# A change to a kernel

A Trainium2 kernel in Tile. Each change is traced through the code before it is run; then its result is given, and at the end why.

## The inputs

From the reference program:

~~~python
D_MODEL = 1024
BATCH = 1
SEQ = 2048
DEPTH = 1
HEAD_DIM = 64
N_HEADS = D_MODEL // HEAD_DIM
N_SB_HEADS = N_HEADS // 2
N_CA_HEADS = N_HEADS - N_SB_HEADS
D_SB = N_SB_HEADS * HEAD_DIM
D_CA = N_CA_HEADS * HEAD_DIM
D_IN = 3 * D_SB + 3 * D_CA
D_FF = 4 * D_MODEL
CHUNK = 64
LEFT_CHUNKS = 8
BAND = (LEFT_CHUNKS + 1) * CHUNK
REL_CLIP = 128
N_REL = 2 * REL_CLIP + 1
Q_BLOCK = 128
EPS = 1e-6
NEG_INF = -1e30
kernel_name = "hybrid_stickbreak_chunkrel_adaln_encoder"
_drawn_inputs = setup_inputs
def setup_inputs(seed: int = 0) -> dict:
    key = jax.random.key(seed)
    ks = jax.random.split(key, 16)
    f32 = jnp.float32
    x = jax.random.normal(ks[0], (BATCH, SEQ, D_MODEL), f32)
    c = jax.random.normal(ks[1], (BATCH, D_MODEL), f32)
    g_norm1 = 1.0 + 0.01 * jax.random.normal(ks[2], (DEPTH, D_MODEL), f32)
    w_in = jax.random.normal(ks[3], (DEPTH, D_MODEL, D_IN), f32) * D_MODEL ** -0.5
    g_q = 1.0 + 0.01 * jax.random.normal(ks[4], (DEPTH, HEAD_DIM), f32)
    g_k = 1.0 + 0.01 * jax.random.normal(ks[5], (DEPTH, HEAD_DIM), f32)
    rel_bias = 0.1 * jax.random.normal(ks[6], (DEPTH, N_CA_HEADS, N_REL), f32)
    w_o = jax.random.normal(ks[7], (DEPTH, D_MODEL, D_MODEL), f32) * D_MODEL ** -0.5
    g_norm2 = 1.0 + 0.01 * jax.random.normal(ks[8], (DEPTH, D_MODEL), f32)
    w1 = jax.random.normal(ks[9], (DEPTH, D_MODEL, D_FF), f32) * D_MODEL ** -0.5
    w2 = jax.random.normal(ks[10], (DEPTH, D_FF, D_MODEL), f32) * D_FF ** -0.5
    w_ada = jax.random.normal(ks[11], (DEPTH, D_MODEL, 6 * D_MODEL), f32) * (0.5 * D_MODEL ** -0.5)
    b_ada = 0.01 * jax.random.normal(ks[12], (DEPTH, 6 * D_MODEL), f32)
    return {"x": x, "c": c, "g_norm1": g_norm1, "w_in": w_in, "g_q": g_q, "g_k": g_k,
            "rel_bias": rel_bias, "w_o": w_o, "g_norm2": g_norm2, "w1": w1, "w2": w2,
            "w_ada": w_ada, "b_ada": b_ada}
def setup_inputs(seed=0):
    import zlib
    import numpy as np
    out = dict(_drawn_inputs(seed))
    spreads = {}
    factors = {'g_norm1': 8.0, 'g_q': 8.0, 'g_k': 8.0, 'rel_bias': 8.0, 'g_norm2': 8.0, 'b_ada': 3.443}
    for name, (base, spread) in spreads.items():
        noise = np.random.default_rng([zlib.crc32(name.encode()), seed]).standard_normal(out[name].shape)
        drawn = base * np.exp(spread * noise) if base else spread * noise
        out[name] = __import__('jax').numpy.asarray(drawn.astype(out[name].dtype))
    for name, factor in factors.items():
        out[name] = (out[name] * factor).astype(out[name].dtype)
    return out
~~~

## The kernel

This version passes the check below. Parts that the changes do not touch are left out, as marked.

~~~python
from contextlib import ExitStack
from itertools import product
import concourse.bass as bass
import concourse.tile as tile
from concourse import mybir
from concourse.masks import make_identity
from concourse._compat import with_exitstack
F32 = mybir.dt.float32
F32R = mybir.dt.float32r
BF16 = mybir.dt.bfloat16
AF = mybir.ActivationFunctionType
ALU = mybir.AluOpType
AX = mybir.AxisListType
PSUM = bass.MemoryType.PSUM
DRAM = bass.MemoryType.DRAM
P = 128
S = 2048
D = 1024
HD = 64
NH = 8
DFF = 4096
KT = D // P
TB = 512
NTB = S // TB
CW = 256
# ... lines 26 to 28 left out
    def __init__(self, tc, eng):
        self.tc, self.eng = tc, eng
# ... lines 31 to 34 left out
    def __init__(self, *homes):
        self.homes = list(homes)
    def tile(self, shape, dtype, tag, name):
        pl, tag, bufs = self.homes.pop(0)
        self.homes.append((pl, tag, bufs))
        return pl.tile(shape, dtype, tag=tag, name=name, bufs=bufs)
class Later:
    def __init__(self):
        self.jobs = []
    def add(self, ticks, job):
        self.jobs.append([ticks, job])
# ... lines 46 to 56 left out
def encoder_kernel(ctx, tc, xT, c, g1, g2, w_in, w_rest, gqk, bias, w_o, w1, w2, w_ada, b_ada, out):
    nc = tc.nc
    act, dve, pool, sp = nc.scalar, nc.vector, nc.gpsimd, nc.sync
# ... lines 60 to 62 left out
    cpool = ctx.enter_context(tc.tile_pool(name="cpool", bufs=1))
    dram = ctx.enter_context(tc.tile_pool(name="dram", bufs=1, space=DRAM))
    rp = ctx.enter_context(tc.tile_pool(name="rp", bufs=2))
    rows = {}
    ring = ctx.enter_context(tc.tile_pool(name="ring", bufs=3))
# ... lines 68 to 73 left out
    hxp = hx.enter_context(tc.tile_pool(name="hxp", bufs=KT))
    def scratch(name, shape, *counts):
        return {i: dram.tile(shape, F32, name=name + "_".join(map(str, i))) for i in product(*map(range, counts))}
# ... lines 77 to 80 left out
    scr_x = scratch("scr_x", [P, TB], NTB, KT)
# ... lines 82 to 98 left out
    mod = cpool.tile([P, 6 * KT], F32, name="mod")
    aff = cpool.tile([P, 2, KT], F32, name="aff")
# ... lines 101 to 106 left out
    later = Later()
    def split(hi, lo, src, lo_eng=None):
        act.copy(hi, src)
        (lo_eng or dve).tensor_tensor(lo, src, hi.bitcast(F32), op=ALU.subtract)
# ... lines 111 to 117 left out
    def norm_sums(pl, src, tg, eng=None, square=None):
# ... lines 119 to 129 left out
        pv = pp.tile([P, TB], F32, tag="ps", name=f"pv{tg}")
# ... lines 131 to 146 left out
    def norm_rstd(pl, pp, acc, tg, meanwhile=None):
# ... lines 148 to 152 left out
        pr = pp.tile([P, TB], F32, tag="ps", name=f"pr{tg}")
# ... lines 154 to 160 left out
        act.activation(x, x, AF.Identity, scale=a, bias=b)
        act.copy(hi, x)
        return lambda: dve.tensor_tensor(lo, x, hi.bitcast(F32), op=ALU.subtract) and None
    def mm3(ps, st_hi, st_lo, mv_hi, mv_lo, first, last, more=False):
        pe.matmul(ps, st_hi, mv_hi, start=first, stop=False, skip_group_check=more)
        pe.matmul(ps, st_hi, mv_lo, start=False, stop=False, skip_group_check=more)
        pe.matmul(ps, st_lo, mv_hi, start=False, stop=last, skip_group_check=more)
    def store_qk(kind, ca, ps, st, pair, tb, g=None):
# ... lines 169 to 173 left out
        at = (ca, tb, pair)
# ... lines 175 to 179 left out
    def load_residual(g, n, pl):
        xr = temp(f"xr{g}_{n}") if drain else pl.tile([P, TB], F32, tag="xr", name=f"xr{g}_{n}")
        sp.dma_start(xr, xT[n * P : (n + 1) * P, g * TB : (g + 1) * TB])
        return xr
    CAQK, VALS = (6, 8), (4, 10)
    WT = 9
    pa, er = ctx.enter_context(ExitStack()), ctx.enter_context(ExitStack())
    if True:
        xp = er.enter_context(tc.tile_pool(name="xp", bufs=KT + 2, side="right"))
        adaw = er.enter_context(tc.tile_pool(name="adaw", bufs=4, side="right"))
        hp = er.enter_context(tc.tile_pool(name="hp", bufs=1, side="right"))
# ... lines 191 to 195 left out
        ppc = er.enter_context(tc.tile_pool(name="ppC", bufs=1, space=PSUM))
# ... lines 197 to 199 left out
        cs = ppc.tile([P, D], F32, name="cs")
# ... lines 201 to 212 left out
        raws, wts, free = {}, {}, [WT]
# ... lines 214 to 216 left out
                raws[key, 0] = ring.tile([P, KT, CW], F32, tag="r8", name=f"wr{key[0]}_{p}")
                src = w_in[p]
            else:
                raws[key, m] = ring.tile([P, KT // 2, TB], F32, tag="r8", name=f"wr{key[0]}_{p}_{m}")
# ... lines 221 to 264 left out
                    ps = pp.tile([P, TB], F32, tag="ps", name=f"pq{nm}_{n}")
# ... lines 266 to 281 left out
                ps = pp.tile([P, TB], F32, tag="ps", name=f"pt{nm}_{tt}")
# ... lines 283 to 314 left out
                def scale(tt=tt, ps=ps, y=y):
                    q = stp.tile([P, TB], F32, tag="qh", name=f"qh{nm}_{tt}", bufs=6)
                    qh.append(q)
                    dve.tensor_tensor(
                        q.rearrange("p (h d) -> p h d", d=HD), ps.rearrange("p (h d) -> p h d", d=HD),
                        y.unsqueeze(2).to_broadcast([P, NH, HD]), op=ALU.mult,
                    )
# ... lines 322 to 324 left out
                        pt = pq.tile([P, TB], F32, tag="ps", name=f"px{nm}_{n}")
# ... lines 326 to 353 left out
        loads = [(key, m) for key in keys for m in range(1 if key[1] < 4 else 2)]
# ... lines 355 to 358 left out
        def load_x(tb, q=None):
# ... lines 360 to 364 left out
        def start_norm(tb, wait, more):
            tg = f"a{tb}"
            acc = norm_sums(np_, lambda k: xts[tb][k], tg)
            def second():
                dg = norm_rstd(np_, pq, acc, tg)
                def third():
                    r = norm_spread(pq, dg, tg)
                    for k, x in enumerate(xts[tb]):
                        dve.scalar_tensor_tensor(x, x, aff[:, 0, k : k + 1], r, op0=ALU.mult, op1=ALU.mult)
                norms.add(more, third)
            norms.add(wait, second)
# ... lines 376 to 383 left out
        whole = {}
# ... lines 385 to 393 left out
        idle = pq.tile([P, TB], F32, tag="ps", name="idle")
# ... lines 395 to 404 left out
                wraw.append(ring.tile([P, 2, 3, CW], F32, tag="r8", name=f"wf{k}"))
# ... lines 406 to 425 left out
        wide = hp.tile([P, KT, 2, 2, CW], F32R, tag="hp", name="wide")
        w2s = [four(w_tile(f"first_{m}")) for m in range(4)]
# ... lines 428 to 443 left out
        pss = [b.tile([P, TB], F32, tag="ps", name=f"pq{p}_3_{n}") for b, (p, n) in zip((pp, pp, pq) * 2, product(first, range(2)))]
# ... lines 445 to 490 left out
        sp = osp
# ... lines 492 to 554 left out
        for _, job in todo:
# ... lines 556 to 561 left out
    if True:
# ... lines 563 to 568 left out
        sp = nc.sync
# ... lines 570 to 593 left out
        def finish(u):
# ... lines 595 to 603 left out
            def add():
                pool.tensor_tensor(o[rows, :], o[rows, :], tmp[rows, :], op=ALU.add)
                if u.h % 2:
                    wait(6 if u.g == 3 else 2, lambda: keep(u, o))
            soon.append(add)
        def wait(steps, job):
            soon.append(job if steps == 1 else lambda: wait(steps - 1, job))
        def keep(u, o):
            os = op.tile([P, 2, TB], F32R, tag="os", name=f"os{u.nm}", bufs=1)
            split(os[:, 0, :], os[:, 1, :], o, pool)
            q = act if u is units[-1] else sp
            q.dma_start(scr_m[u.g, u.ca * 4 + u.h // 2], os.bitcast(F32))
            if u.ca and u.h == NH - 1 and u.g > 0:
                filler.append(Filler(outproj, u.g))
        pend = {}
        class Unit:
            def __init__(self, h, g, first, last):
                self.h, self.g, self.first, self.last = h, g, first, last
                self.nm = f"{self.ca}_{h}_{g}"
                self.ws = []
                self.wt = {}
# ... lines 625 to 650 left out
        class SB(Unit):
            ca = 0
            def __init__(self, h, g, c):
                self.c = c
                super().__init__(h, g, c == g, c == NTB - 1)
                self.nm += f"_{c}"
                self.diag = c == g
                self.weight = 0.7 if self.diag else 1.0
                self.blocks = [(kb, 0, kb + 1 if self.diag else 4) for kb in (3, 2, 1, 0)]
            def load(self):
                if self.first:
                    pend["q"] = load_q(0, self.h, self.g)
                    pend["last"] = [None] * 4
                self.q = pend["q"]
                self.carry = pend["last"]
                self.k = self.shared("k", lambda: load_k(0, self.h, self.c, 1, f"{self.g}_{self.c}"))
# ... lines 667 to 680 left out
            def soft1(self, qi):
# ... lines 682 to 690 left out
                op, begin = (ALU.max, masked[:, :n]) if self.diag else (ALU.add, zero.to_broadcast([P, n]))
# ... lines 692 to 702 left out
        class CA(Unit):
            ca = 1
            def __init__(self, h, g):
                super().__init__(h, g, True, True)
                self.weight = 0.9 * (1 if g < NTB - 1 else 0.75)
                self.nk = min(2 * TB, S - g * TB)
                order = [3] + [kb for kb in (4, 2, 1, 0, 5, 6, 7) if kb < self.nk // P]
                self.blocks = [(kb, max(0, kb - 4), min(4, kb + 1)) for kb in order]
            def load(self):
# ... lines 712 to 718 left out
                self.bt = op.tile([P, WIN], F32, tag="bias", name=f"bias{h}_{g}", bufs=2)
# ... lines 720 to 767 left out
            def soft2(self, qi):
# ... lines 769 to 775 left out
                def scale():
                    dve.reciprocal(r, l)
                    pool.tensor_tensor(e[:, :n], e[:, :n], r.to_broadcast([P, n]), op=ALU.mult)
# ... lines 779 to 785 left out
        class Filler:
            def __init__(self, make, *x):
                self.tiles, self.ws, self.loaders = [], [], []
                self.gen = make(self, *x)
                self.src = next(self.gen)
            def fetch(self, n):
                while len(self.tiles) < n:
                    pl = (hx2, hxp, hxp)[turn[0] % 3]
# ... lines 794 to 802 left out
            def load(self):
                if self.loaders:
                    self.ws.append(self.loaders.pop(0)())
# ... lines 806 to 813 left out
        def fill_qkv(self, tb, ht, pieces):
            self.tiles = ht or []
            wide = [p for p in pieces if p in VALS]
            def narrow_load(piece, i):
                w = ring.tile([P, KT // 2, 2, CW], F32R, tag="r8", name=f"fw{tb}_{piece}_{i}")
                ldq.dma_start(w.bitcast(F32), scr_w[piece,][:, i * 4 : i * 4 + 4, :, :])
                return {i * 4 + k: w[:, k] for k in range(KT // 2)}
            def wide_load(piece, k, n):
                if n == 2:
                    w = ring.tile([P, 2, 2, TB], F32R, tag="r8", name=f"fw{tb}_{piece}_{k}")
                else:
                    pl = (hx2, hxp, hxp)[turn[0] % 3]
# ... lines 826 to 828 left out
            def loads(piece):
                if piece not in wide:
                    return [lambda i=i: narrow_load(piece, i) for i in range(2)]
                halves = [(0, 1), (1, 1), (2, 1), (3, 1), (4, 2), (6, 2)]
                if piece != wide[0]:
                    halves = [(0, 2), (2, 1), (3, 1), (4, 1), (5, 1), (6, 2)]
                return [lambda k=k, n=n: wide_load(piece, k, n) for k, n in halves]
            parts = [{} for _ in pieces]
            banks = [(n, j) for n, piece in enumerate(pieces) for j in range(4 if piece in wide else 2)]
            plan = {}
            for n, piece in enumerate(pieces[1:], 1):
                at, old = banks.index((n, 0)) - 1, pieces[n - 1]
# ... lines 841 to 854 left out
            for at, (n, j) in enumerate(banks):
# ... lines 856 to 858 left out
                ps = dense.tile([P, TB], F32, tag="ps", name=f"p{nm}")
# ... lines 860 to 872 left out
                def keep():
# ... lines 874 to 876 left out
                    else:
# ... lines 878 to 881 left out
                        for hf, sv in enumerate(svs):
                            half = ps[:, hf * CW : (hf + 1) * CW].rearrange("p (h d) -> p h d", d=HD)
# ... lines 884 to 892 left out
        def outproj(self, g):
            def load(n):
                w = ring.tile([P, 2, KT, P], F32R, tag="r8", name=f"ow{g}_{n}")
                sp.dma_start(w.bitcast(F32), scr_wo[n,])
                return w
# ... lines 898 to 914 left out
                ps = dense.tile([P, TB], F32, tag="ps", name=f"po{g}_{n}")
# ... lines 916 to 922 left out
        def finish_row(g, n, ps, xr):
# ... lines 924 to 934 left out
            def add(sq):
                pool.tensor_tensor(rows[g], rows[g], sq, op=ALU.add)
                if n == KT - 1:
                    later.add(3, second)
            def second():
                pv = norm_columns(dense, rows[g], f"m{g}")
                def powers():
                    y = norm_powers(op, pv, f"m{g}")
                    later.add(2, lambda: spread(y))
                later.add(1, powers)
# ... lines 945 to 947 left out
            def third(dg):
                pr = dense.tile([P, TB], F32, tag="ps", name=f"prm{g}")
# ... lines 950 to 952 left out
            if n == 0:
                rows[g] = rp.tile([P, TB], F32, tag="r", name=f"r{g}")
            soon.append(square)
        LAG = 8
        STEPS = 4
# ... lines 958 to 970 left out
        def fill(part, more=0):
# ... lines 972 to 995 left out
        def load(u):
            need = (10,) if u.ca else (2, 3, 0, 1) + ((4,) if u.g == 0 else ())
            if u.g < 2:
                while not all((p, u.g) in have for p in need):
                    for job in soon:
                        job()
                    soon.clear()
                    force(filler[0])
            u.load()
# ... lines 1005 to 1010 left out
        for _ in range(2):
# ... lines 1012 to 1016 left out
        hx2 = hx.enter_context(tc.tile_pool(name="hx2", bufs=KT // 2))
# ... lines 1018 to 1031 left out
        steps = [(u, st) for u in units for st in range(STEPS)]
        turns = {STEPS * n: 4 if u.ca else 8 for n, u in enumerate(units) if n and u.ca != units[n - 1].ca}
        for i in range(len(steps) + LAG):
# ... lines 1035 to 1044 left out
            js = []
            if back is not None:
                nb = len(back.blocks)
                js = range(nb * bs // STEPS, nb * (bs + 1) // STEPS)
# ... lines 1049 to 1063 left out
            if i + 1 < len(steps):
                u, st = steps[i + 1]
                u.scores(st)
            fill(front.weight if front else 0.6, turns.get(i, 0))
            later.tick()
        for u, j in late:
            value(u, j)
        while soon:
            soon.pop(0)()
        later.flush()
    sp = osp
    drain.append(True)
# ... lines 1076 to 1084 stand in the diff
        tp = pm.enter_context(tc.tile_pool(name="tp", bufs=7, side="right"))
        spare = pm.enter_context(tc.tile_pool(name="spare", bufs=1, side="right"))
        accp = pm.enter_context(tc.tile_pool(name="accp", bufs=12, side="right"))
        hop = {k: pm.enter_context(tc.tile_pool(name=f"hop{k}", bufs=1, side="right")) for k in range(2)}
        np2 = pm.enter_context(tc.tile_pool(name="np2", bufs=2, side="right"))
        pp = Banks(zb, zb, ab, db, zb, zb, ab, db)
        def operand(src, nm, eng=None, dst=None):
            o = opp.tile([P, 2, TB], F32R, tag="op", name=f"op{nm}") if dst is None else dst
            split(o[:, 0, :], o[:, 1, :], src, eng)
            return o
        homes = [ring, ring, spare, ring]
        def raw_pair(shape, dtype, name):
            homes.append(homes.pop(0))
            return homes[-1].tile(shape, dtype, tag="r8", name=name)
        def column_sum(eng, out, a, b, op):
            eng.tensor_tensor(out, a, b, op=op)
            return out
        def temp(nm):
            return tp.tile([P, TB], F32, tag="t", name=f"t{nm}")
        def kept(nm):
            return accp.tile([P, TB], F32, tag="c", name=f"c{nm}")
        def bank(nm):
            return pp.tile([P, TB], F32, tag="ps", name=f"ps{nm}")
        steps, jobs = [], {}
        def at(n, job):
            jobs.setdefault(n, []).append(job)
        hops = {}
        def norm2(tb, step):
            acc = rp.tile([P, TB], F32, tag="r", name=f"r{tb}")
            xs = {}
            def load(k):
                xs[k] = temp(f"xn{tb}_{k}")
                sp.dma_start(xs[k], scr_x[tb, k])
            def add(k):
                x = xs.pop(k)
                act.activation(x if k else acc, x, AF.Square)
                if k:
                    dve.tensor_tensor(acc, acc, x, op=ALU.add)
            def second():
                dg = norm_rstd(np2, pp, acc, f"m{tb}")
                def third():
                    pr = bank(f"r{tb}")
                    for i in range(4):
                        pe.matmul(pr[:, i * P : (i + 1) * P], ones, dg[:, i, :], start=True, stop=True)
                    dve.tensor_copy(acc, pr)
# ... lines 1130 to 1138 stand in the diff
            def load():
                for nm, tb, kk in tiles:
                    y[nm] = home(f"y{mb}_{k}_{nm}")
                    sp.dma_start(y[nm], scr_x[tb, kk])
            def high(i, nm):
                hops[i, k] = hop[k].tile([P, 2, TB], F32R, tag=f"h{i}_{k}", name=f"h{mb}_{i}_{k}")
                act.copy(hops[i, k][:, 0, :], y[nm])
            def low(i, nm):
                dve.tensor_tensor(hops[i, k][:, 1, :], y[nm], hops[i, k][:, 0, :].bitcast(F32), op=ALU.subtract)
            def less(nm, a, b):
                column_sum(dve, y[nm], y[a], y[b], ALU.subtract)
            def scale():
# ... lines 1151 to 1158 left out
            def mixed():
# ... lines 1160 to 1163 left out
                low(2, "21")
                less("12", "22", "12")
                high(7, "12")
            def rest():
                low(5, "11")
                less("22", "22", "11")
                high(6, "22")
                low(7, "12")
                less("21", "21", "22")
                high(4, "21")
                low(6, "22")
                low(4, "21")
# ... lines 1176 to 1181 stand in the diff
                pass
        class First(Step):
# ... lines 1184 to 1190 stand in the diff
                    return
                d, j, i = self.fetch(), self.j, self.i
                src = {1: d["11"], 2: d["12"], 4: d["22"]}.get(i)
                self.w = operand(d["S", i] if src is None else src, f"w{self.nm}", dst=home)
# ... lines 1195 to 1201 stand in the diff
                return d
            def fetch(self):
                d = self.load()
                if "11" not in d:
                    self.sums(d)
                return d
            def sums(self, d):
                for s in range(2):
                    d[f"{s + 1}1"] = d[s][:, 0:HK, :].rearrange("p k f -> p (k f)")
                    d[f"{s + 1}2"] = d[s][:, HK:KT, :].rearrange("p k f -> p (k f)")
                s1, s2, s4 = (temp(f"s{self.nm}_{n}") for n in (0, 1, 3))
                s3 = d["21"]
                column_sum(pool, s1, d["21"], d["22"], ALU.add)
                column_sum(pool, s2, s1, d["11"], ALU.subtract)
                column_sum(pool, s3, d["11"], d["21"], ALU.subtract)
                column_sum(pool, s4, d["12"], s2, ALU.subtract)
# ... lines 1218 to 1224 stand in the diff
                for k in range(HK):
                    ks = slice(k * P, (k + 1) * P)
# ... lines 1227 to 1258 stand in the diff
                    later.add(2, end)
            def hidden(self, c, i=None):
                act.activation(c, c, AF.Relu)
                act.activation(c, c, AF.Square)
                if i:
                    later.add(2, lambda: self.keep(i, c))
# ... lines 1265 to 1354 stand in the diff
                self.g, self.n = g, n
                self.tiles = 0 if at else KT
                self.frees = KT if at == KT - 1 else 0
            def fetch(self, *ks):
                for k in range(*ks):
                    m = Mixed.parts[k] = opp.tile([P, 2, TB], F32R, tag="op", name=f"opm{self.g}_{k}")
                    sp.dma_start(m.bitcast(F32), scr_m[self.g, k])
            def load(self):
                g, n = self.g, self.n
                self.w = resident.pop(n, None)
                if self.w is None:
                    self.w = ring.tile([P, 2, KT, P], F32R, tag="r8", name=f"wo{g}_{n}")
                    sp.dma_start(self.w.bitcast(F32), scr_wo[n,])
            def load_row(self):
                g, n = self.g, self.n
                self.xr = kept(f"xr{g}_{n}")
                sp.dma_start(self.xr, xT[n * P : (n + 1) * P, g * TB : (g + 1) * TB])
            def run(self):
                g, n = self.g, self.n
                w = self.w
                ps = bank(f"o{g}_{n}")
                for k in range(KT):
                    m = Mixed.parts[k]
                    mm3(ps, w[:, 0, k, :], w[:, 1, k, :], m[:, 0, :], m[:, 1, :], k == 0, k == KT - 1)
# ... lines 1379 to 1384 stand in the diff
            steps[n].then = lambda n=n: (
                steps[n + LEFT].load() if n + LEFT < KT else steps[KT].fetch() if n + LEFT == KT else None
# ... lines 1387 to 1413 stand in the diff
                blocks[k][n]()
        left = filler.pop(0)
        def row():
            while force(left) is False:
                pass
            while len(stores) > 2:
                stores.pop(0)()
            return force(left)
        steps[0].fetch(0, KT // 2)
# ... lines 1423 to 1437 left out
        hop.update({k: pm.enter_context(tc.tile_pool(name=f"hop{k}", bufs=1)) for k in (2, 3)})
        for n in set(resident) - set(range(KT - LEFT, KT)):
            del resident[n]
        for m in range(LEFT):
            steps[m].load()
        pieces = ((0, 3), (1, 1)), ((1, 2), (2, 0)), ((1, 3), (2, 1)), ((2, 2), (3, 0)), ((2, 3), (3, 1)), ((3, 2),), ((3, 3),)
        for n, now in enumerate(pieces):
            for k, m in now:
                at(n, lambda k=k, m=m: some(k, m))
        ready, used = KT, 0
# ... lines 1448 to 1454 stand in the diff
            for m in (0, 1) if n == 0 else (n + 1,):
                if m < KT:
                    steps[m].load_row()
            if n == KT - 1:
                firsts = spare.tile([P, 2, 2, TB], F32R, tag="r8", name="opr")
                for m in range(2):
# ... lines 1461 to 1467 stand in the diff
    import numpy as np
    rel = np.clip(np.arange(640)[None, :] - np.arange(P)[:, None], -128, 128) + 128
    col = lambda v: v.reshape(-1, P).T
    return {
# ... lines 1472 to 1474 left out
        "g2": col(i["g_norm2"][0]),
        "w_in": i["w_in"][0][:, : 4 * CW].reshape(KT, P, 4, CW).transpose(2, 1, 0, 3),
        "w_rest": i["w_in"][0][:, 4 * CW :].reshape(KT, P, 4, TB).transpose(2, 1, 0, 3),
        "gqk": np.stack([np.concatenate([i[n][0]] * 2) for n in ("g_q", "g_k")], axis=1),
# ... lines 1479 to 1485 stand in the diff
def kernel(**inputs):
    import numpy as np
    import concourse.bacc as _bacc
    from concourse.bass_utils import run_bass_kernel_spmd as _run
# ... lines 1490 to 1495 left out
    out = nc.dram_tensor("out_0_dram", (D, S), F32, kind="ExternalOutput").ap()
# ... lines 1497 to 1501 left out
~~~

## The check

Each version is built for the chip and then run in the instruction-level simulator with its race detector on. The run must end, and the outputs must be finite and agree with the reference within bounds. A version can fail by a data race, a semaphore race, a deadlock, NaN or inf, wrong values, a read of memory that it has not written, or a refusal by the build. The simulator fills memory that was never written with NaN and refuses most reads of bytes that still belong to an earlier tile. Tile gives a tile its slot at its first write; tiles of one tag take their slots in the order in which the code first writes them, while other ready work may be reordered; a deadlock over slots is found when the kernel is built.

## Change 1, to the kernel above

~~~diff
--- before.py
+++ after.py
@@ -1076,9 +1076,16 @@
     ph.close()
     NP = DFF // P // 2
     HK = KT // 2
-    PRODUCTS = (1, 6, 5, 7, 2, 3, 4)
+    FIRST = (1, 2, 5, 3, 6, 7, 4)
+    INNER = (1, 6, 2, 5, 7, 3, 4)
+    OUTER = (1, 5, 3, 6, 2, 7, 4)
+    HP = NP // 2
+    CN = TB // 2
     scr_hid = scratch("scr_hid", [P, 2, TB], 2, 8, NP // 2)
-    scr_s = scratch("scr_s", [P, 2, TB], 7, NP // 2)
+    SUMS = {6: 0, 7: 1, 3: 2, 5: 3}
+    BLOCKS = {1: 0, 2: 1, 4: 2}
+    scr_s = {pr: dram.tile([P, 4, HP, CN], F32, name=f"scr_s{pr}") for pr in range(1, 8)}
+    scr_t = {pr: dram.tile([P, 3, HP, CN], F32, name=f"scr_t{pr}") for pr in (3, 5, 6, 7)}
     pm = ctx.enter_context(ExitStack())
     if True:
         opp = pm.enter_context(tc.tile_pool(name="opp", bufs=8, side="right"))
@@ -1130,9 +1137,9 @@
                     rows[tb] = acc
                 later.add(3, third)
             for k in range(KT):
-                at(step + k, lambda k=k: load(k))
-                at(step + k + 4, lambda k=k: add(k))
-            at(step + KT + 4, lambda: later.add(2, second))
+                at(step + 3 * k, lambda k=k: load(k))
+                at(step + 3 * k + 4, lambda k=k: add(k))
+            at(step + 3 * KT + 4, lambda: later.add(2, second))
         def right_blocks(mb, k, home):
             y = {}
             tiles = [(nm, 2 * mb + tb, k + HK * kk) for nm, tb, kk in (("11", 1, 0), ("12", 0, 0), ("21", 1, 1), ("22", 0, 1))]
@@ -1176,6 +1183,8 @@
             return load, scale, mixed, rest
         class Step:
             tiles = frees = 1
+            earliest = 0
+            then = None
             def prepare(self):
                 pass
             def run(self):
@@ -1184,7 +1193,7 @@
             pair = {}
             def __init__(self, mb, j, i):
                 self.mb, self.j, self.i, self.nm = mb, j, i, f"{mb}_{j}_{i}"
-                if mb and j == 0 and i in PRODUCTS[:2]:
+                if mb and j == 0 and i in FIRST[:2]:
                     self.tiles = self.frees = 0
             def prepare(self, home=None):
                 if (home is None) != (self.tiles > 0):
@@ -1195,7 +1204,7 @@
             def load(self):
                 d, j = First.pair.setdefault((self.mb, self.j), {}), self.j
                 if not d:
-                    t = raw_pair([P, 2, KT, P], F32, f"w1_{self.mb}_{j}")
+                    t = ring.tile([P, 2, KT, P], F32, tag="r8", name=f"w1_{self.mb}_{j}")
                     for s in range(2):
                         d[s] = t[:, s]
                         sp.dma_start(d[s], w1[2 * j + s])
@@ -1218,7 +1227,7 @@
                 d["S", 5], d["S", 6], d["S", 7], d["S", 3] = s1, s2, s3, s4
             def run(self):
                 d, i, nm = First.pair[self.mb, self.j], self.i, self.nm
-                home = {2: 1, 4: 7}.get(i, i)
+                home = HOME[i]
                 if home == i:
                     d["ps", i] = bank(nm)
                 ps = d["ps", home]
@@ -1227,32 +1236,30 @@
                     h = hops[i, k]
                     first, last = home == i and k == 0, k == HK - 1
                     mm3(ps, self.w[:, 0, ks], self.w[:, 1, ks], h[:, 0, :], h[:, 1, :], first, last, home != i)
-                if i == 1:
-                    d["u"] = kept(f"u{nm}")
-                    act.copy(d["u"], ps)
-                if i == 6:
-                    column_sum(dve, d["u"], ps, d["u"], ALU.add)
-                if i == 5:
-                    d["v"] = column_sum(dve, kept(f"v{nm}"), ps, d["u"], ALU.add)
-                if i == 7:
-                    d["c22"] = self.hidden(column_sum(dve, kept(f"x{nm}"), ps, d["v"], ALU.add), 3)
+                if i in (1, 5):
+                    d["p", i] = kept(f"p{nm}")
+                    act.copy(d["p", i], ps)
                 if i == 2:
                     d["c11"] = kept(f"y{nm}")
                     act.activation(d["c11"], ps, AF.Relu)
                     act.activation(d["c11"], d["c11"], AF.Square)
                     c11 = d["c11"]
                     later.add(2, lambda: self.keep(1, c11))
-                if i == 3:
-                    c12 = self.hidden(column_sum(dve, d["v"], ps, d["v"], ALU.add))
+                if i == 6:
+                    u = column_sum(dve, kept(f"u{nm}"), ps, d["p", 1], ALU.add)
+                    d["c12"] = self.hidden(column_sum(dve, u, d["ps", 5], u, ALU.add))
+                if i == 7:
+                    u = column_sum(dve, kept(f"v{nm}"), ps, d["p", 1], ALU.add)
+                    c22 = d["c22"] = self.hidden(column_sum(dve, d["p", 5], u, d["p", 5], ALU.add), 3)
                     def rest():
-                        t1 = column_sum(dve, kept(f"a{nm}"), c12, d["c11"], ALU.subtract)
+                        t1 = column_sum(dve, u, d["c12"], d["c11"], ALU.subtract)
                         self.keep(5, t1)
-                        d["t2"] = column_sum(dve, kept(f"b{nm}"), d["c22"], t1, ALU.subtract)
+                        d["t2"] = column_sum(dve, kept(f"b{nm}"), c22, t1, ALU.subtract)
                         self.keep(6, d["t2"])
-                        self.keep(7, column_sum(dve, c12, d["c22"], c12, ALU.subtract))
+                        self.keep(7, column_sum(dve, d["c12"], c22, d["c12"], ALU.subtract))
                     later.add(2, rest)
                 if i == 4:
-                    c21 = self.hidden(column_sum(dve, d["u"], ps, d["u"], ALU.add), 2)
+                    c21 = self.hidden(column_sum(dve, d["p", 1], ps, d["p", 1], ALU.add), 2)
                     def end():
                         self.keep(4, column_sum(dve, kept(f"e{nm}"), c21, d["t2"], ALU.subtract))
                         del First.pair[self.mb, self.j]
@@ -1265,90 +1272,191 @@
                 return c
             def keep(self, i, src):
                 sp.dma_start(scr_hid[self.mb, i, self.j // 2][:, self.j % 2, :], src)
-        def second_sums(j, step):
+        def second_sums(u, step):
+            t = []
+            low, high = slice(0, 1), slice(1, 2)
+            def load():
+                for n, pl in enumerate((ring, spare)):
+                    t.append(pl.tile([P, 4, 2, CN], F32, tag="r8", name=f"w2s{u}_{n}"))
+                    sp.dma_start(t[n], w2[u + n * HP].rearrange("p s r n c -> p (s r) n c"))
+            def inner(n):
+                v = {nm: t[n][:, q].rearrange("p n c -> p (n c)") for q, nm in enumerate(("11", "21", "12", "22"))}
+                sums = (("22", "21", "22", ALU.add), ("21", "11", "21", ALU.subtract))
+                sums += (("11", "22", "11", ALU.subtract), ("12", "12", "11", ALU.subtract))
+                for dst, a, b, op in sums:
+                    column_sum(dve, v[dst], v[a], v[b], op)
+            def store(pr, n, h):
+                sp.dma_start(scr_s[pr][:, :, u, :], t[n][:, :, h, :])
+            at(step - 4, load)
+            for n in range(2):
+                at(step + n, lambda n=n: inner(n))
+            at(step + 1, lambda: store(1, 0, 0))
+            at(step + 2, lambda: [store(2, 1, 0), store(4, 1, 1)])
+            outer_sums(t, scr_s, slice(0, 4), u, step + 4)
+        def third_sums(u, step):
             t = []
             def load():
-                t.append(raw_pair([P, 2, 2, TB], F32, f"w2s_{j}"))
-                for s in range(2):
-                    sp.dma_start(t[0][:, s].rearrange("p r n -> p (r n)"), w2[2 * j + s])
-            def out(i, dst, a, b, op):
-                tile = {nm: t[0][:, s, r, :] for nm, s, r in (("11", 0, 0), ("21", 0, 1), ("12", 1, 0), ("22", 1, 1))}
-                column_sum(dve, tile[dst], tile[a], tile[b], op)
-                sp.dma_start(scr_s[i - 1 if i < 7 else 0, j // 2][:, j % 2, :], tile[dst])
-            at(step - (6 if j else 0), load)
+                for n, pl in enumerate((ring, spare)):
+                    t.append(pl.tile([P, 3, 2, CN], F32, tag="r8", name=f"w2t{u}_{n}"))
+                    w = w2[u + n * HP].rearrange("p s r n c -> p (s r) n c")
+                    sp.dma_start(t[n][:, 0], w[:, 0])
+                    sp.dma_start(t[n][:, 1:3], w[:, 2:4])
+            at(step - 5, load)
+            outer_sums(t, scr_t, slice(0, 3), u, step)
+        def outer_sums(t, scr, cs, u, step):
+            def out(pr, dst, a, b, op):
+                v = {nm: t[n][:, cs, h, :] for nm, n, h in (("11", 0, 0), ("12", 1, 0), ("21", 0, 1), ("22", 1, 1))}
+                column_sum(pool, v[dst], v[a], v[b], op)
+                later.add(2, lambda: sp.dma_start(scr[pr][:, :, u, :], v[dst]))
             sums = ((5, "22", "21", "22", ALU.add), (7, "21", "11", "21", ALU.subtract))
             sums += ((6, "11", "22", "11", ALU.subtract), (3, "12", "12", "11", ALU.subtract))
             for n, x in enumerate(sums):
-                at(step + n + (0 if j else 4), lambda x=x: out(*x))
+                at(step + n // 2, lambda x=x: out(*x))
         class Second(Step):
-            tiles = frees = 2
-            banks, raws, whole = {}, {}, {}
-            def __init__(self, mb, i, j):
-                self.mb, self.i, self.j, self.nm = mb, i, j, f"{mb}_{i}_{j}"
+            loads, raws, halves, outs, banks = {}, {}, {}, {}, {}
+            def __init__(self, begin, a, q, k):
+                self.a, self.q, self.k = a, q, k
+                self.i, self.pr = INNER[a], OUTER[q]
+                self.nm = f"{self.i}_{self.pr}_{k}"
+                self.n = begin + HP * (len(OUTER) * a + q) + k
+                if not a and not q:
+                    self.earliest = begin - 2
             def load(self):
-                mb, i, j = self.mb, self.i, self.j
-                t = raw_pair([P, 2, 2, TB], F32, f"hw{self.nm}")
-                h, w = t[:, 0], t[:, 1]
-                sp.dma_start(h, scr_hid[mb, i, j // 2])
-                if i in (1, 2, 4):
-                    r, s = {1: (0, 0), 2: (0, 1), 4: (1, 1)}[i]
-                    for q in range(2):
-                        sp.dma_start(w[:, q, :], w2[2 * (j + q) + s][:, r * TB : (r + 1) * TB])
+                i, pr = self.i, self.pr
+                t = raw_pair([P, HP, CN], F32, f"l{self.nm}")
+                if i in SUMS:
+                    src = scr_s[pr][:, SUMS[i]]
+                elif pr in scr_t:
+                    src = scr_t[pr][:, BLOCKS[i]]
                 else:
-                    sp.dma_start(w, scr_s[i - 1 if i < 7 else 0, j // 2])
-                Second.raws[mb, i, j // 2] = h, w
+                    s, r = {1: (0, 0), 2: (1, 0), 4: (1, 1)}[i]
+                    js, h = {1: (0, 0), 2: (HP, 0), 4: (HP, 1)}[pr]
+                    src = w2[js : js + HP, :, s, r, h, :].rearrange("j p c -> p j c")
+                sp.dma_start(t, src)
+                Second.raws[self.a, self.q] = t
             def prepare(self):
-                mb, i, j = self.mb, self.i, self.j
-                h, w = Second.raws[mb, i, j // 2]
-                self.h = operand(h[:, j % 2, :], f"h{self.nm}")
-                self.w = operand(w[:, j % 2, :], f"v{self.nm}")
+                a, q, k = self.a, self.q, self.k
+                if k % 2 == 0:
+                    m = k // 2
+                    o = Second.l = hop[m].tile([P, 2, 2, CN], F32R, tag=f"h3_{m}", name=f"ol{self.nm}")
+                    split(o[:, 0], o[:, 1], Second.raws[a, q][:, k : k + 2, :])
+                self.l = Second.l
+                nm = {1: "11", 5: "12", 3: "22", 6: "12", 2: "21", 7: "11", 4: "21"}[self.pr]
+                self.r = operand(Second.halves[a, nm, k // 2][:, k % 2, :], f"r{self.nm}")
             def run(self):
-                mb, i, j = self.mb, self.i, self.j
-                if j == 0:
-                    Second.banks[i] = [bank(f"{self.nm}_{n}") for n in range(HK)]
-                if i not in (1, 6, 5):
-                    if j == NP // 2 - 1:
-                        self.load_base()
-                    if NP // 2 + 2 < j <= NP // 2 + 2 + HK:
-                        self.base(j - NP // 2 - 3)
-                for n in range(HK):
+                pr, k = self.pr, self.k
+                home = HOME[pr]
+                for n in range(2):
+                    if k == 0 and home == pr:
+                        Second.banks[home, n] = bank(f"{self.nm}_{n}")
+                    ps = Second.banks[home, n]
                     ns = slice(n * P, (n + 1) * P)
                     mm3(
-                        Second.banks[i][n], self.w[:, 0, ns], self.w[:, 1, ns], self.h[:, 0, :], self.h[:, 1, :],
-                        j == 0, j == NP - 1,
+                        ps, self.l[:, 0, k % 2, ns], self.l[:, 1, k % 2, ns], self.r[:, 0, :], self.r[:, 1, :],
+                        k == 0 and home == pr, k == HP - 1, home != pr,
                     )
-                if j == NP - 1:
-                    for n in range(HK):
-                        self.out(n, Second.banks[i][n])
-            def load_base(self):
-                i, d = self.i, Second.whole
-                for n in range(HK):
-                    d["x", n] = temp(f"x{self.nm}_{n}")
-                    sp.dma_start(d["x", n], scr_x[2 * self.mb + (i in (2, 4)), n + HK * (i in (7, 4))])
-            def base(self, n):
-                i, d = self.i, Second.whole
-                nn = n + HK * (i in (7, 4))
-                x, u = d["x", n], d[{7: "v", 2: "s", 3: "v", 4: "u"}[i], n]
-                dve.scalar_tensor_tensor(x, u, mod[:, 5 * KT + nn : 5 * KT + nn + 1], x, op0=ALU.mult, op1=ALU.add)
-            def out(self, n, ps):
-                i, d = self.i, Second.whole
-                tb = 2 * self.mb + (i in (2, 4))
-                if i == 1:
-                    d["s", n] = kept(f"s{self.nm}_{n}")
-                    act.copy(d["s", n], ps)
+                if k == HP - 1:
+                    self.end()
+            def end(self):
+                a, i, pr = self.a, self.i, self.pr
+                ps = lambda home: [Second.banks[home, n] for n in range(2)]
+                o = Second.outs
+                if pr in (1, 5):
+                    p = o["p", pr] = hop[pr // 3 + 2].tile([P, 2, TB], F32, tag=f"h7_{pr // 3 + 2}", name=f"p{self.nm}")
+                    for n, x in enumerate(ps(pr)):
+                        act.copy(p[:, n, :], x)
+                    self.more((("12", 1), ("21", 1), ("22", 1)) if pr == 1 else (("22", 5),))
+                if pr == 6:
+                    self.result("12", ps(6), ps(5))
+                if pr == 2:
+                    self.result("11", ps(1))
+                if pr == 7:
+                    self.result("22", ps(6))
+                if pr == 4:
+                    self.result("21", ps(6))
+            def target(self, b):
+                return accs[{1: "s", 6: "u", 2: "s", 5: "s", 7: "u", 3: "v", 4: "u"}[self.i], b]
+            def more(self, blocks):
+                for b, pr in blocks:
+                    begun = (b, self.a) in Second.outs
+                    if self.i in (1, 5) and not begun:
+                        Second.outs[b, self.a] = [Second.outs["p", pr][:, n, :] for n in range(2)]
+                        continue
+                    before = Second.outs[b, self.a] if begun else accs["s" if self.i == 6 else "", b] if self.i == 6 else self.target(b)
+                    for n in range(2):
+                        column_sum(pool, self.target(b)[n], before[n], Second.outs["p", pr][:, n, :], ALU.add)
+                    Second.outs[b, self.a] = self.target(b)
+            def result(self, b, *banks):
+                i, t = self.i, self.target(b)
+                before = Second.outs.pop((b, self.a), None)
+                if before is None and i not in (1, 5):
+                    before = accs["s", b] if i == 6 else t
+                if i in OUTS and i != 7:
+                    self.add(b, before)
+                    for ps in banks:
+                        self.add(b, ps)
+                    self.give(b)
                     return
-                if i == 6:
-                    d["u", n] = column_sum(dve, kept(f"u{self.nm}_{n}"), ps, d["s", n], ALU.add)
-                    return
+                for ps in banks:
+                    for n in range(2):
+                        if before is None:
+                            act.copy(t[n], ps[n])
+                        else:
+                            column_sum(dve, t[n], ps[n], before[n], ALU.add)
+                    before = t
                 if i == 5:
-                    d["v", n] = column_sum(dve, kept(f"v{self.nm}_{n}"), ps, d["u", n], ALU.add)
-                    return
+                    for n in range(2):
+                        column_sum(pool, accs["v", b][n], accs["u", b][n], t[n], ALU.add)
                 if i == 7:
-                    column_sum(dve, d["u", n], ps, d["u", n], ALU.add)
-                nn = n + HK * (i in (7, 4))
-                x = d["x", n]
-                dve.scalar_tensor_tensor(x, ps, mod[:, 5 * KT + nn : 5 * KT + nn + 1], x, op0=ALU.mult, op1=ALU.add)
-                sp.dma_start(out[nn * P : (nn + 1) * P, tb * TB : (tb + 1) * TB], x)
+                    self.add(b, accs["s", b])
+                    self.add(b, t)
+                    self.give(b)
+            def rows(self, b):
+                r, t = OUTS[self.i]
+                h, mb = int(b[0]) - 1, 2 - int(b[1])
+                return [KT // 2 * r + 2 * h + n for n in range(2)], 2 * mb + 1 - t
+            def load_base(self, b):
+                ns, tb = self.rows(b)
+                Second.outs["x", b] = [temp(f"x{self.i}_{b}_{n}") for n in ns]
+                for n, x in zip(ns, Second.outs["x", b]):
+                    sp.dma_start(x, scr_x[tb, n])
+            def add(self, b, src):
+                for n, x, y in zip(self.rows(b)[0], Second.outs["x", b], src):
+                    dve.scalar_tensor_tensor(x, y, mod[:, 5 * KT + n : 5 * KT + n + 1], x, op0=ALU.mult, op1=ALU.add)
+            def give(self, b):
+                ns, tb = self.rows(b)
+                for n, x in zip(ns, Second.outs.pop(("x", b))):
+                    sp.dma_start(out[n * P : (n + 1) * P, tb * TB : (tb + 1) * TB], x)
+        HOME = {1: 1, 2: 1, 5: 5, 3: 5, 6: 6, 7: 6, 4: 6}
+        OUTS = {2: (0, 0), 7: (1, 1), 3: (0, 1), 4: (1, 0)}
+        accs = {}
+        def half(a, nm, g, tag):
+            t = hop[g].tile([P, 2, TB], F32, tag=f"{tag}_{g}", name=f"b{INNER[a]}_{nm}_{g}")
+            j, mb = {"11": (0, 1), "12": (0, 0), "21": (HP // 2, 1), "22": (HP // 2, 0)}[nm]
+            sp.dma_start(t, scr_hid[mb, INNER[a], j + g])
+            Second.halves[a, nm, g] = t
+        def half_sum(a, dst, x, y, g):
+            h = Second.halves
+            column_sum(pool, h[a, dst, g], h[a, x, g], h[a, y, g], ALU.subtract)
+        def second(begin):
+            steps.extend(Second(begin, a, q, k) for a in range(7) for q in range(7) for k in range(HP))
+            for a in range(7):
+                f = begin + 7 * HP * a
+                for g in range(HP // 2):
+                    at(f - 18 + 2 * g if a else begin - 6 + g // 2, lambda a=a, g=g: half(a, "11", g, "h1"))
+                    at(f - 14 + 2 * g if a else begin - 5 + g // 2, lambda a=a, g=g: half(a, "12", g, "h2"))
+                    at(f - 4 + 2 * g if a else begin - 3 + g // 2, lambda a=a, g=g: half(a, "22", g, "h5"))
+                    at(f + 13 + 2 * g, lambda a=a, g=g: half(a, "21", g, "h5"))
+                    at(f - 5 + 2 * g if a else begin - 2 + g // 2, lambda a=a, g=g: half_sum(a, "12", "12", "11", g))
+                    at(f + 11 + 2 * g, lambda a=a, g=g: half_sum(a, "12", "22", "12", g))
+                    at(f + 27 + 2 * g, lambda a=a, g=g: half_sum(a, "11", "12", "11", g))
+                    at(f + 35 + 2 * g, lambda a=a, g=g: half_sum(a, "21", "21", "12", g))
+                for q in range(7):
+                    s = steps[f + HP * q]
+                    at(f + HP * q - 18 if a or q > 2 else begin - 4 + q, s.load)
+                    if INNER[a] in OUTS and OUTER[q] in (6, 2, 7, 4):
+                        b = {6: "12", 2: "11", 7: "22", 4: "21"}[OUTER[q]]
+                        at(f + HP * q - 5, lambda s=s, b=b: s.load_base(b))
         class Mixed(Step):
             parts = {}
             def __init__(self, g, n, at):
@@ -1379,6 +1487,14 @@
                 self.then()
                 residual(g, n, ps, self.xr)
                 later.add(2, stores.pop())
+        def build_accs():
+            for m, (nm, b) in enumerate(product("suv", ("11", "12", "21", "22"))):
+                if m < 6:
+                    accs[nm, b] = [kept(f"{nm}{b}_{n}") for n in range(2)]
+                else:
+                    k, tag = (m - 6) % 4, "h6" if m < 10 else "h4"
+                    t = hop[k].tile([P, 2, TB], F32, tag=f"{tag}_{k}", name=f"{nm}{b}")
+                    accs[nm, b] = [t[:, n, :] for n in range(2)]
         LEFT = 3
         steps += [Mixed(0, (KT - LEFT + n) % KT, n) for n in range(KT)]
         for n in range(KT):
@@ -1387,27 +1503,58 @@
             )
         for mb in (1, 0):
             begin = len(steps)
-            steps += [First(mb, j, i) for j in range(NP) for i in PRODUCTS]
+            steps += [First(mb, j, i) for j in range(NP) for i in FIRST]
             for j in range(NP):
                 f = steps[begin + 7 * j]
-                if mb:
-                    second_sums(j, begin + 7 * j + 2)
+                if j < HP:
+                    (second_sums if mb else third_sums)(j, begin + 12 * j + (7 if mb else 6))
                 if j > mb:
                     at(begin + max(7 * j - 13, 2 if mb else -6), f.load)
                     at(begin + 7 * j - 9, f.fetch)
             if not mb:
                 at(begin - 8, steps[begin].load)
-            if mb:
-                end = len(steps)
-                norm2(1, end - 8)
-                norm2(0, end)
+            else:
+                norm2(1, begin + 18)
+                norm2(0, begin + 48)
+        second(len(steps))
+        def next_blocks(end):
+            y = {}
+            tiles = [(nm, tb, kk) for nm, tb, kk in (("11", 1, 0), ("12", 0, 0), ("21", 1, 1), ("22", 0, 1))]
+            wide = {}
+            def load(k):
+                if k < 2:
+                    wide[k] = (ring, spare)[k].tile([P, 4, TB], F32, tag="r8", name=f"yw{k}")
+                for n, (nm, tb, kk) in enumerate(tiles):
+                    y[k, nm] = wide[k][:, n, :] if k < 2 else (None, None, temp, kept)[k](f"y0_{k}_{nm}")
+                    sp.dma_start(y[k, nm], scr_x[tb, k + HK * kk])
+            def scale(k):
+                for nm, tb, kk in tiles:
+                    kk = k + HK * kk
+                    dve.tensor_tensor(y[k, nm], y[k, nm], rows[tb], op=ALU.mult)
+                    act.activation(
+                        y[k, nm], y[k, nm], AF.Identity, scale=aff[:, 1, kk : kk + 1],
+                        bias=mod[:, 3 * KT + kk : 3 * KT + kk + 1],
+                    )
+            def fill(i, nm):
                 for k in range(HK):
-                    begins = end + 16 + 10 * k
-                    for n, job in zip((0, 5, 7, 9), right_blocks(0, k, temp)):
-                        at(begins + n, job)
-            steps += [Second(mb, i, j) for i in PRODUCTS for j in range(NP)]
-            for n in range(begin + 7 * NP, len(steps), 2):
-                at(n - 7 - max(0, begin + 7 * NP + 4 - n) // 2 * mb, steps[n].load)
+                    hops[i, k] = hop[k].tile([P, 2, TB], F32R, tag=f"h{i}_{k}", name=f"h0_{i}_{k}")
+                    split(hops[i, k][:, 0, :], hops[i, k][:, 1, :], y[k, nm])
+            def less(eng, nm, a, b):
+                for k in range(HK):
+                    column_sum(eng, y[k, nm], y[k, a], y[k, b], ALU.subtract)
+            for k, n in enumerate((-13, -13, -14, -13)):
+                at(end + n, lambda k=k: load(k))
+                at(end + n + 4, lambda k=k: scale(k))
+            fills = ((1, "11"), (2, "21"), (5, "11"), (3, "22"), (6, "22"), (7, "12"), (4, "21"))
+            after = {1: (pool, "11", "12", "11"), 5: (pool, "12", "22", "12"), 3: (dve, "22", "22", "11")}
+            after |= {6: (pool, "21", "21", "22")}
+            for n, (i, nm) in enumerate(fills):
+                def job(i=i, nm=nm):
+                    fill(i, nm)
+                    if i in after:
+                        less(*after[i])
+                steps[end - 7 + n].then = job
+        next_blocks(KT + 7 * NP)
         blocks = [right_blocks(1, k, kept if k else temp) for k in range(HK)]
         def some(k, *ns):
             for n in ns:
@@ -1448,7 +1595,7 @@
         ahead = iter(steps[1:])
         nxt = next(ahead)
         for n, s in enumerate(steps):
-            while nxt is not None and ready - used + nxt.tiles <= 8:
+            while nxt is not None and ready - used + nxt.tiles <= 8 and n >= nxt.earliest:
                 nxt.prepare()
                 ready += nxt.tiles
                 nxt = next(ahead, None)
@@ -1461,7 +1608,11 @@
                     steps[KT + m].prepare(firsts[:, m])
             for job in jobs.get(n, ()):
                 job()
+            if n == len(steps) - 7 * 7 * HP:
+                build_accs()
             s.run()
+            if s.then and n >= KT:
+                s.then()
             used += s.frees
             later.tick()
 def _lay_out(i):
@@ -1479,7 +1630,7 @@
         "bias": i["rel_bias"][0][:, rel],
         "w_o": i["w_o"][0].reshape(KT, P, KT, P).transpose(2, 1, 0, 3),
         "w1": i["w1"][0].reshape(KT, P, DFF // P, P).transpose(2, 1, 0, 3),
-        "w2": i["w2"][0].reshape(DFF // P, P, D),
+        "w2": i["w2"][0].reshape(DFF // P // 2, 2, P, 2, 2, D // 4).transpose(0, 2, 1, 3, 4, 5),
         "w_ada": i["w_ada"][0].T,
         "b_ada": col(i["b_ada"][0]),
     }
~~~

### Trace

1. The hunks in order.
 - Constants: `PRODUCTS` becomes `FIRST`, `INNER`, `OUTER`; HP = 8 and CN = 256, since NP = 4096/128/2 = 16. `scr_s` is now per product, [P,4,8,256]; `scr_t` holds products 3, 5, 6, 7.
 - `norm2`: one x row block every 3 steps.
 - `Step`: gains `earliest` and `then`.
 - `First`: `ring` replaces `raw_pair`; new bank homes and sums.
 - `second_sums`, `third_sums`, `outer_sums`: w2 sums into DRAM.
 - `Second`: nested 7×7 products, `hop` tags h1, h2, h5, h3_m, h7, and `accs`.
 - `build_accs`, `next_blocks`: new users of `kept`, `temp`, `hop`, `ring`, `spare`.
 - Main loop: `earliest`, `build_accs`, `then`. Host layout: w2 as (16, P, 2, 2, 2, 256).

2. Host layout of w2. Rows DFF/P/2 = 16, 2, P=128; columns 2, 2, 256; transpose (0,2,1,3,4,5) gives [j, p, s, r, h, c]. `w2[u + n * HP].rearrange("p s r n c -> p (s r) n c")` reads [P,4,2,256], which is the tile. `w2[js : js + HP, :, s, r, h, :].rearrange("j p c -> p j c")` gives [P,8,256], the `raw_pair` shape. In (s r) order q = 0..3 is (0,0),(0,1),(1,0),(1,1), named "11","21","12","22". `BLOCKS` has 1→0, 2→1, 4→2, with `third_sums` taking q 0, 2, 3, so index 1 is (1,0) = "12" and index 2 is "22". The direct path uses {1:(0,0), 2:(1,0), 4:(1,1)}. These agree. The DRAM declaration from the host array is in left-out lines.

3. Inner sums: 22←21+22 (S5), 21←11−21 (S7), 11←22−11 (S6), 12←12−11 (S3). `SUMS = {6:0, 7:1, 3:2, 5:3}` puts 6 at q0 ("11"), 7 at q1 ("21"), 3 at q2 ("12"), 5 at q3 ("22"). Consistent. `outer_sums` stores 5←"22", 7←"21", 6←"11", 3←"12", and `store(1,0,0)`, `store(2,1,0)`, `store(4,1,1)` save blocks 11, 12, 22 of the inner sums before the outer sums overwrite them from step+4 on. Tile orders the write after the earlier DMA reads.

4. Do the First products stay right? Winograd: p1 = M1, bank 1 then accumulates product 2 (FIRST 1, 2). i=1 copies ps before i=2 continues with `home != i`, start False. c11 = M1+M2. Bank 5 takes 5, then 3: p5 is copied after 5, ps5 after 3 is M5+M3. i=6: u = M6+M1; c12 = u + ps5 = M1+M6+M5+M3. i=7: ps6 = M6+M7, u = M1+M6+M7; c22 = u+p5. i=4: ps6 = M6+M7+M4; c21 adds p1. The old code had c12 = M1+M6+M5+M3, c22 = M1+M6+M7+M5 and c21 = M1+M6+M7+M4. They match. `d["p", 1]` is consumed by i=6, 7, then 4 in place. `u` in `rest` is the i=7 local: after c22 is made, u is free for t1. `d["c12"]` is ready at i=6; i=7's `rest` runs two ticks later, before `end`.

5. `kept` tags: accp bufs=12. Per j: p1, p5, y(c11), u(c12), v, b(t2), e = 7 tiles. Slot 12 back is allocated in program order; the writer waits for the oldest tile's release. At j+1's sixth tile the first of j (p1) must be done; p1 serves until j's `end`, two ticks after i=4. With 7 per j, a tile at position 12 later belongs to j+1 after its fifth; j has finished by then. This closes.

6. Rotation of PSUM `Banks(zb, zb, ab, db, zb, zb, ab, db)`: 3 banks per (j) in First; d["ps",1], 5, 6 live. A reallocation comes when the earlier bank is read. Eight homes cycle, bufs not shown. In `Second` per product sextet: HOME 1, 5, 6 two banks each, six banks per a; next a allocates two more (8), then homes 1 of the previous a again. Released by the `end` results, all earlier in program order: bank 1's last reader is pr=2, bank 5's pr=6 (position 3). Both close.

7. Accumulation flags. `mm3` with `first = k == 0 and home == pr` and last at k=HP−1. Product 5 stops, copies, then 3 continues with start False onto set bits. The Trainium skill's PSUM page says a matmul without `first_mm` adds where the bit is set, and that the hardware allows a synchronised read mid-group. [P,512] fp32 fills one bank, so no sibling group clears it.

8. Index check of `Second`. The left operand `self.l[:,0,k%2,ns]` with ns of 128 of 256 columns gives two output blocks; right [P,512]. OUTER order (1,5,3,6,2,7,4) with halves 1:"11", 5:"12", 3:"22", 6:"12", 2:"21", 7:"11", 4:"21". The right sums: loads 11, 12, 22, 21; 12←12−11 (T5) before pr 5; at f+11, 12←22−12 (T6); f+27, 11←12−11 (T7); f+35, 21←21−12 (T4).

9. Timing of those against prepares, up to 8 tiles ahead. Product positions: 1: f..f+7, 5: f+8.., 3: f+16.., 6: f+24.., 2: f+32.., 7: f+40.., 4: f+48... Prepare runs before jobs in loop n and about 8 steps ahead. T5 g=3 at f−5+6 = f+1 for k=6,7 at f+14, prepared at about f+6: good. For g=0, f−5, needed at f+8, prepared at f+1. Reads of old 12 (pr 5) finish preparing by f+8; overwrite at f+11 good; pr 6 prepared from f+17 while T6 spans f+11..f+17, with g=3 used by k=6 at f+30, prepared f+23. Good. T7 at f+27..33; pr 7 prepared from f+33, k=6 at f+39. pr 1 used 11 earlier. T4 at f+35..41; pr 4 prepared from f+41. pr 2 (21) prepared f+25..32, before f+35. Good. "21" loads at f+13..19 into h5 after "22": "22" is read by pr 3 (prepared f+9..16) and by T6 at f+11..17. With tag h5_g and bufs=1, half("21",g) at f+13+2g is first written after `half_sum` T6 (f+11+2g) in program order; does pr 3 prepare (k=2g at f+16+2g, prepared f+9+2g, k=2g+1 at f+10+2g) precede? Yes.

10. First a: 11 at begin−6 + g//2, 12 at begin−5.., 22 at begin−3.., T5 at begin−2... `earliest = begin − 2` on every a=0, q=0 step holds prepares until n = begin−2. "11" g=2,3 is loaded at begin−5. But hop tags h1, h2, h5 at begin−6 are the First operands of mb 0: product INNER order FIRST = (1,2,5,3,6,7,4) on the last j occupies the final seven steps begin−7..begin−1. Product 1 runs at begin−7, 2 at begin−6, 5 at begin−5. At iteration n jobs run before `s.run()`: the "11" g=0 job at begin−6 follows run of product 1 at begin−7. The "12" job at begin−5 follows product 2's run at begin−6. "22" (h5) at begin−3 follows product 5 at begin−5. Good. Is the hop tile of tag `h1_g` the same size ([P,2,512] 4 bytes)? Yes.

11. Second load of scr_hid data: mb 0's last j=15 keeps land after the load? `half(0,"11")` reads mb 1, "12" reads scr_hid[0, 1, 0+g], j pairs 0..3; "22" reads mb 0 j pairs 4+g, g up to 3 = pair 7, including j=15. Product index INNER[0] = 1: keep(1) by c11, made at i=2, step begin−6, with `later.add(2)`, so issued at the tick ending about begin−5 or begin−4. Load of pair 7 occurs at begin−3+1 = begin−2. Written earlier in program order. a=1 uses INNER 6, loaded at f−18, far later. "21" is mb 1. Good.

12. Tags h3_m, h7, h6, h4. `prepare` of the first `Second` allocates h3_0 at n ≥ begin−2; product 3 last runs at begin−4. Good. h3_m with bufs=1 for m=0..3: o for next q, m=0 is first written 8 steps later; readers are run of k=0,1 of the previous q. Prepared at up to 8 ahead: step s+8 is prepared when used permits, ready−used+1 ≤ 8: at iteration n, ready−used ≤ 8 counts steps n..n+7, so step n+7 is prepared before step n runs. Step n+8 (the same m) is prepared after step n ran, when k=0; but m covers k and k+1: preparing k=0 of q+1 (step 8) occurs at iteration 1, before step 1 (k=1 of q, same tile h3_0) has run. Step 1 reads Second.l tile h3_0 of the old q; the new allocation's first write is emitted at iteration 1, ahead of step 1's matmul.

13. Does that block? Iteration 1: ready−used before: at the start ready counts prepared, used counts `frees` of runs done. Main line: `while ready - used + nxt.tiles <= 8`. After run 0, used = 1 and ready = 8 relative, so 7+1 ≤ 8 prepares step 8 before `s.run()` of step 1. Then `split(o...)` writes the new h3_0, waiting on the release of the old h3_0, whose release depends on all its accessors, including step 1's matmuls traced later. Whether that is a deadlock rests on queues: the ACT copy waits for PE step 1; PE step 1 needs `self.r` of step 1, already prepared, and the bank, already open. ACT and DVE have nothing that step 1 needs behind the split. The writer follows the last release only if the release counts later-traced accessors.

14. Can Tile tolerate it? The release depends on all accessors, and scheduling happens at context exit, so a later-traced read of the old tile is still known. The slot goes to the new tile at its first write once the old accessors are scheduled; step 1's PE reads do not depend on the split. The step 1 matmul depends on already ordered copies and PSUM; no cycle. Step 8's `operand` r follows on opp slot of step 0, also free.

15. Does `ready` at `Second` start equal that bound? tiles = 1 and frees = 1 for Second; First mb 0 j=0 has two zeros for FIRST[:2], covered by `firsts` style homes only for mb = 1. `if mb and j == 0 and i in FIRST[:2]` matches: `steps[KT + m].prepare(firsts[:, m])` m = 0, 1 are FIRST 1 and 2. Product 2 uses d["12"], existing after fetch. Good.

16. `earliest` in-order effect: at iteration begin−2 preparation of Second steps resumes. At begin−2, steps begin−2 and begin−1 occupy 2, so steps begin..begin+5 are prepared: k=0..5 of q=0. They read halves[0,"11",0..2], loaded, and `raws[0,0]` loaded at begin−4. `s.load` for q=1 runs at begin−3, q=2 at begin−2, q=3 at f+24−18 = f+6. Good. `raws` use homes ring, ring, spare, ring: four slots, loads about 18 steps ahead, at most three live. Good. But `second_sums`/`third_sums` use `ring` and `spare` too: third at begin + 12u + 6 − 5, u=7 gives begin+85 of 112; done.

17. `next_blocks(end)`, end = KT+112 = the start of mb 0: y in ring[P,4,512] and spare, each 8 KiB, the r8 size. Loads at end−13 and end−14; `spare` bufs=1 last `second_sums` u=7 at begin+91, its stores through begin+97+; end−13 = begin+99. outer at step+4 = begin+95 and 96, stores two ticks later, by begin+98. In order. The k=2 `temp` and k=3 `kept`: four each; tp 7, accp 12. `kept` y0_3 four tiles live end−13..end, while First j=14,15 and mb 0 j=0 allocate 7 each. Order of first writes: j=14 begins at end−14: p1 is written at end−14, then y0_3's four tiles at end−13, then the remaining 6 of j=14, one of j=15 fills 12. j=15's second tile needs p1 of j=14, done. Then j=15's third (position 14) needs y0_3's "11" slot, i.e. y[3,"11"] released. j=15 runs end−7..end−1: p1 at end−7, y(c11) at end−6, p5 at end−5. Does y[3,"11"] last serve later?

18. Readers of y[3,"11"] from end−7 on: fill at `steps[end−7].then` (product 1), `less` "11"←12−11, fill at steps[end−5] (product 5), and `less(dve,"22","22","11")` after product 3 at steps[end−4].then. So "11" is live until end−4. First writes in exact order: p1_14 (end−14), y0_3 ×4 (DMA, slots 2–5), c11_14 (6), p5_14 (7), u_14 (8), v_14 (9), b_14 (10), p1_15? e_14: i=4 at end−8 plus 2 ticks, after c11_15. So slot 11 = p1_15 at end−7, 12 = c11_15 or e_14. The other of e_14/c11_15 takes slot 1 (p1_14, freed by e's own hidden reading chain). Here p1_14 is `c21`, read by e: `column_sum(kept(e), c21, t2)`. If e_14 is the 13th, it needs p1_14's slot, which e itself reads.

19. Settle that order. `later.add(2, ...)` from `hidden` at i=4, iteration end−8; `later.add(2, self.keep)` and `later.add(2, end)`. `tick` ends iteration end−8 (1 left) and end−7 (fires), so e_14 comes after p1_15 (end−7) and before c11_15 (end−6). e_14 is position 12, c11_15 is 13, taking p1_14's slot, whose readers (e_14) are done. p5_15 is position 14 at iteration end−5 and needs the slot of the first y0_3 tile, "11". Do the accessors needed lie after it? p5_15's `act.copy(d["p",5], ps)` is traced in `s.run()` at end−5, before `s.then()` at end−5, which traces fill(5,"11") with `split` → `act.copy(hi, src)` on ACT reading y[3,"11"], and end−4's `less` on DVE.

20. So p5_15's ACT copy waits for y[3,"11"]'s release, which needs a later-traced ACT copy of the same tile. Is it a cycle, or may Tile reorder? The release depends on fill(5)'s copy and on `less(dve,"22","22","11")`. The latter follows fill(3,"22"), whose hop tag h3_3 write waits on product 3's matmul of j=15 at end−4. That matmul accumulates into d["ps",5], the bank p5_15 must copy first, since product 3 overwrites it (WAR). Cycle: p5_15 waits for y[3,"11"] → less → fill(3,"22")? The `less` writes "22", so it follows fill 3's read of "22"; fill 3 needs h3_3's release; that needs product 3's matmul; that waits for p5_15. Closed, if y[3] "11" is the 14th-back tile.

21. Does the count hold? The order in `tiles` is "11","12","21","22", first written by DMA at end−13 for k=3. Offsets zip (-13,-13,-14,-13): k=2 at −14, k=3 at −13. The jobs at iteration end−13 precede its run (c11_14). e_13 is written by later in iteration end−14: i=4 of j=13 at end−15, so the tick of end−14, after p1_14. Thus between p1_14 and y0_3 lies e_13. Positions from p1_14: 1 p1_14, 2 e_13, 3–6 y0_3, 7 c11_14, 8 p5_14, 9 u, 10 v, 11 b_14, 12 p1_15, 13 e_14 (needs position 1, p1_14).

22. e_14 is then the 13th tile, and bufs=12 demands the slot of p1_14, which is e_14's own input c21 (`column_sum(dve, d["p",1], ps, d["p",1])`). e_14's write cannot start until p1_14's release, and the release depends on e_14's read. Check b_14's place: `rest` fires two ticks after i=7 (end−9), at tick end−8, before p1_15 at end−7: yes. v_14 at i=7. All six are counted. `homes`/`raw_pair` do not use accp, and norm2's `kept` is not used. If other left-out code shared tag "c" the count only grows. This self-wait closes on one instruction, in program order, on every schedule.

23. Weighing: arithmetic, layout and half-tile timing hold. The 12-slot `accp` ring around `next_blocks` meets a slot wait that cannot end: e_14 against p1_14, and behind it p5_15 against y[3,"11"]. The forecast is a slot deadlock found at build, with doubt only about the tick convention in the left-out `Later`.

Verdict before the run: it deadlocks (chance of passing: 35 in 100).

### Result

The version passed the check. It also gave the right result on a Trainium2 chip.

## Why change 1 passed

A near version deadlocked:

~~~text
DeadlockException: Deadlock detected!
Tile w2s1_1_17730 (needed by I-17731, InstDMACopy from kernel.py::33) is waiting for a slot of tag 'r8' of pool 'spare' (bufs=1); all of that tag's slots are held by w2s0_1_17542.
If the tiles on a line above must be live at the same time, raise bufs= for their tag or give some of them another tag.
  line 1650, in kernel: with tile.TileContext(nc) as tc:
~~~

From that version to this one:

~~~diff
--- before.py
+++ after.py
@@ -1288,5 +1288,5 @@
             def store(pr, n, h):
                 sp.dma_start(scr_s[pr][:, :, u, :], t[n][:, :, h, :])
-            at(step - 6, load)
+            at(step - 4, load)
             for n in range(2):
                 at(step + n, lambda n=n: inner(n))
@@ -1312,5 +1312,5 @@
             sums += ((6, "11", "22", "11", ALU.subtract), (3, "12", "12", "11", ALU.subtract))
             for n, x in enumerate(sums):
-                at(step + n, lambda x=x: out(*x))
+                at(step + n // 2, lambda x=x: out(*x))
         class Second(Step):
             loads, raws, halves, outs, banks = {}, {}, {}, {}, {}
@@ -1443,6 +1443,4 @@
             for a in range(7):
                 f = begin + 7 * HP * a
-                def when(n, early):
-                    return f + n if a else min(begin + early, f + n)
                 for g in range(HP // 2):
                     at(f - 18 + 2 * g if a else begin - 6 + g // 2, lambda a=a, g=g: half(a, "11", g, "h1"))
@@ -1510,5 +1508,5 @@
                 f = steps[begin + 7 * j]
                 if j < HP:
-                    (second_sums if mb else third_sums)(j, begin + 12 * j + (4 if j or not mb else 8))
+                    (second_sums if mb else third_sums)(j, begin + 12 * j + (7 if mb else 6))
                 if j > mb:
                     at(begin + max(7 * j - 13, 2 if mb else -6), f.load)
@@ -1545,5 +1543,5 @@
                 for k in range(HK):
                     column_sum(eng, y[k, nm], y[k, a], y[k, b], ALU.subtract)
-            for k, n in enumerate((-20, -19, -14, -13)):
+            for k, n in enumerate((-13, -13, -14, -13)):
                 at(end + n, lambda k=k: load(k))
                 at(end + n + 4, lambda k=k: scale(k))
~~~

The tightest place is pool `spare`, tag `r8`, which has one slot. `second_sums` for u=1 must not load before the u=0 tile has had its last access.

Now u=0 has step begin+7. Its `outer_sums` run at begin+11 and begin+12, and their stores follow by `later.add(2, ...)`, at begin+14 at the latest. u=1 has step begin+19, and `at(step - 4, load)` puts its load at begin+15.

In the near version the steps were begin+8 and begin+16, with the load at begin+10. The u=0 outer sums came only at begin+12 to begin+15. The message names exactly this pair: `w2s1_1` waits while `w2s0_1` holds the slot. The load and the u=0 stores both go through `sp`, so the blocked load likely stood in front of the stores that would free the slot.

The changed offsets also move two more first writes behind the last access of the tile that held the slot; their near forms were not reached in a run. `yw1` loads at begin+99, after the u=7 stores (begin+98 at the latest); before, it would have loaded at begin+93. With begin now that of mb=0, `third_sums` u=0 loads at begin+1, after the last `fill` (at begin-1); before, it would have loaded at begin-1, ahead of that `fill`.

The rule comes from the message: a first write waits while all slots of its tag are held. The run and the chip both passed.

The trace in hindsight. Step 22 went wrong: "bufs=12 demands the slot of p1_14". It assumed fixed rotation, the 13th tile taking the first tile's slot; step 5 has the same flaw. A tile waits for a slot when every slot of the tag is held, not for one fixed slot. The given wording, "Tile gives a tile its slot at its first write", together with bufs=12, asks for a count of live tiles.

At e_14 that count is p1_14, b_14, p1_15, the four y0_3 tiles and e_14 itself, which is eight. The readers of c11_14, p5_14, u_14 and v_14 are all traced by the end of `rest`, so their slots can come free. Steps 17 to 21 number the slots by the same assumption, so step 20's cycle falls with it, and step 23 rests on both. The passing run met neither deadlock.

Step 17 timed the last sums tile against `yw1` correctly, but no step compared `at(step - 4, load)` for u+1 with the stores of u, the place where the near version failed. Step 15 also misplaced the two zero-tile steps: `if mb and j == 0 and i in FIRST[:2]` gives them to mb=1, not to mb 0.

To carry over. When loads and sums are rescheduled around a one-slot tag, time each next load against the last store of the tile holding the slot, at the first, last and hand-over trips. For a tag with many slots, count the live tiles instead of assuming rotation.
